# A change to a kernel

A Trainium2 kernel in Tile for eight cores. Each change is traced through the code before it is run; then its result is given, and at the end why.

## The inputs

From the reference program:

~~~python
D_MODEL = 1024
BATCH = 1
SEQ = 1024
DEPTH = 1
HEAD_DIM = 64
SWA_Q_HEADS = 8
SWA_KV_HEADS = 2
SWA_GROUP = SWA_Q_HEADS // SWA_KV_HEADS
WINDOW = 128
SWA_BLOCK = 128
DIFF_HEADS = 4
DIFF_QBLOCK = 128
ROPE_THETA = 10000.0
N_EXPERTS = 32
TOP_K = 4
D_FF = D_MODEL
SWIGLU_LIMIT = 7.0
SWIGLU_ALPHA = 1.702
MOE_BLOCK = 128
RMS_EPS = 1e-5
SWA_Q_W = SWA_Q_HEADS * HEAD_DIM
SWA_KV_W = SWA_KV_HEADS * HEAD_DIM
DIFF_QK_W = DIFF_HEADS * 2 * HEAD_DIM
DIFF_V_W = DIFF_HEADS * 2 * HEAD_DIM
IN_SPLITS = (SWA_Q_W, SWA_KV_W, SWA_KV_W, DIFF_QK_W, DIFF_QK_W, DIFF_V_W, D_MODEL, D_MODEL)
IN_WIDTH = sum(IN_SPLITS)
kernel_name = "hybrid_swa_sink_diffattn_gated_moe"
_drawn_inputs = setup_float32
def setup_float32(seed: int = 0) -> dict:
    key = jax.random.key(0)
    ks = jax.random.split(key, 22)
    n = lambda k, shape, s: jax.random.normal(k, shape, jnp.float32) * s
    L, D, E, F = DEPTH, D_MODEL, N_EXPERTS, D_FF
    return {
        "x": n(ks[0], (BATCH, SEQ, D), 1.0),
        "attn_norm_g": 1.0 + n(ks[1], (L, D), 0.01),
        "w_in": n(ks[2], (L, D, IN_WIDTH), D ** -0.5),
        "b_in": n(ks[3], (L, IN_WIDTH), 0.02),
        "swa_sinks": n(ks[4], (L, SWA_Q_HEADS), 0.5),
        "diff_lambda_q1": n(ks[5], (L, HEAD_DIM), 0.1),
        "diff_lambda_k1": n(ks[6], (L, HEAD_DIM), 0.1),
        "diff_lambda_q2": n(ks[7], (L, HEAD_DIM), 0.1),
        "diff_lambda_k2": n(ks[8], (L, HEAD_DIM), 0.1),
        "diff_subln_g": 1.0 + n(ks[9], (L, 2 * HEAD_DIM), 0.01),
        "w_swa_out": n(ks[10], (L, SWA_Q_W, D), SWA_Q_W ** -0.5),
        "w_diff_out": n(ks[11], (L, DIFF_V_W, D), DIFF_V_W ** -0.5),
        "w_o": n(ks[12], (L, D, D), D ** -0.5),
        "ffn_norm_g": 1.0 + n(ks[13], (L, D), 0.01),
        "router_w": n(ks[14], (L, D, E), D ** -0.5),
        "router_b": n(ks[15], (L, E), 0.01),
        "w1": n(ks[16], (L, E, D, 2 * F), D ** -0.5),
        "b1": n(ks[17], (L, E, 2 * F), 0.01),
        "w2": n(ks[18], (L, E, F, D), F ** -0.5),
        "b2": n(ks[19], (L, E, D), 0.01),
        "final_norm_g": 1.0 + n(ks[20], (D,), 0.01),
    }
def setup_float32(seed=0):
    import zlib
    import numpy as np
    out = dict(_drawn_inputs(seed))
    spreads = {}
    factors = {'swa_sinks': 7.391,
     'diff_lambda_q1': 29.08,
     'diff_subln_g': 7.894,
     'b1': 8.0,
     'b2': 46.537,
     'final_norm_g': 200.0,
     'ffn_norm_g': 2.922,
     'router_b': 8.872}
    for name, (base, spread) in spreads.items():
        noise = np.random.default_rng([zlib.crc32(name.encode()), seed]).standard_normal(out[name].shape)
        drawn = base * np.exp(spread * noise) if base else spread * noise
        out[name] = __import__('jax').numpy.asarray(drawn.astype(out[name].dtype))
    for name, factor in factors.items():
        out[name] = (out[name] * factor).astype(out[name].dtype)
    return out
def setup_inputs():
    return {k: jnp.asarray(v).astype(jnp.bfloat16) for k, v in setup_float32(0).items()}
~~~

## The kernel

This version passes the check below. Parts that the changes do not touch are left out, as marked.

~~~python
import math
import ml_dtypes
import numpy as np
import concourse.bass as bass
from concourse import mybir
F32 = mybir.dt.float32
BF16 = mybir.dt.bfloat16
FP16 = mybir.dt.float16
U32 = mybir.dt.uint32
I32 = mybir.dt.int32
ACT = mybir.ActivationFunctionType
ALU = mybir.AluOpType
AX = mybir.AxisListType
SEQ = 1024
D = 1024
# ... lines 16 to 30 stand in the diff
    inv = 10000.0 ** (-np.arange(0, 64, 2, dtype=np.float32) / 64)
    ang = pos[:, None] * inv[None, :].astype(np.float32)
    c, s = np.cos(ang).T, np.sin(ang).T
    c64 = np.concatenate([c, c], 0)
    s64 = np.concatenate([-s, s], 0)
    tab = np.stack([np.concatenate([c64, c64], 0), np.concatenate([s64, s64], 0)], 1)
    return tab.astype(np.float16)
def _consts():
    i = np.arange(128)
    ident = np.eye(128)
# ... lines 41 to 44 left out
    tri = (i[:, None] < i[None, :]).astype(np.float64)
    ones = np.ones((128, 128))
    iota = np.broadcast_to(np.arange(128)[None, :], (128, 128))
    return np.concatenate([ident, perm, tri, ones, iota], 1).astype(np.float16)
# ... lines 49 to 53 left out
def _f_consts():
    p = np.arange(128)[:, None]
    thr = np.broadcast_to(np.array([128.0 * j for j in range(NT)] + [1e9])[None, :], (128, NT + 1))
    tokid = np.arange(NT)[None, :] * 128 + p
    return np.concatenate([thr, tokid, p, SEQ + p, -(SEQ + p)], 1).astype(np.float32)
def kernel(tc, ins, outs):
    nc = tc.nc
    out = outs[0]
    pid = nc.partition_id()
# ... lines 63 to 69 left out
    hdram = nc.dram_tensor("h_all", [SEQ, D], FP16)
    ydram = nc.dram_tensor("y_part", [SEQ + 128, D], BF16)
    from contextlib import ExitStack
    with ExitStack() as stk:
        cp = stk.enter_context(tc.sbuf_pool(name="consts", bufs=1))
# ... lines 75 to 84 left out
        def psC(shape):
            return psp[0].tile(shape, F32, name="psC", tag="C", bufs=nbuf["C"])
        def dep(i, on):
            if on is not None:
                tc.add_manual_dep(i.ins, on.ins.name, mybir.DependencyInfo(mybir.DependencyClass.Sync, mybir.DependencyReason.DATA), reason="prefetch order")
# ... lines 90 to 99 left out
        ident = cst[:, 0:128]
        perm = cst[:, 128:256]
        tri = cst[:, 256:384]
        ones = cst[:, 384:512]
        iota = cst[:, 512:640]
# ... lines 105 to 118 left out
        gall = cp.tile([128, NT, 32], F32, name="gall")
# ... lines 120 to 146 left out
        for h in range(2):
            hs = slice(h * 512, (h + 1) * 512)
            xn = wk.tile([128, 512], FP16, name="xn", tag="xn")
            nc.vector.scalar_tensor_tensor(xn[:], xl[:, hs], r1[:, 0:1], gat[:, hs], op0=ALU.mult, op1=ALU.mult)
            for k in range(4):
                nc.tensor.transpose(tp[:, h * 512 + k * 128 : h * 512 + (k + 1) * 128], xn[:, k * 128 : (k + 1) * 128], ident)
            nc.scalar.copy(hm[:].rearrange("p k c -> p (k c)")[:, hs], tp[:, hs])
        with tc.collective(replica_groups=GROUPS, shared_outs=[hA[:]], sems=2) as cc:
            incs = []
            for h in range(2):
                ks = slice(4 * h, 4 * h + 4)
# ... lines 158 to 160 left out
        mark = ap.tile([128, 1], FP16, name="mark")
        after_ag = nc.vector.tensor_copy(mark[:], hA[:, 7, 7, 127:128])
        bqf = ap.tile([128, 2], F32, name="bqf")
        dep(nc.vector.tensor_scalar(bqf[:, 0:1], bqk[:, 0:1], 0.125, None, op0=ALU.mult), after_ag)
        dep(nc.vector.tensor_copy(bqf[:, 1:2], bqk[:, 1:2]), after_ag)
        tab = ap.tile([128, 2, SEQ], FP16, name="tab")
        dep(nc.sync.dma_start(out=tab[:], in_=tab_d[:, :, :]), after_ag)
        dep(nc.sync.dma_start(out=wvg[:, :, 0:128], in_=wcols(1792 + (pid // 2) * 128, 128)), after_ag)
        dep(nc.sync.dma_start(out=wvg[:, :, 128:192], in_=wcols(640 + (pid // 4) * 64, 64)), after_ag)
        dep(nc.sync.dma_start(out=wvg[:, :, 192:320], in_=wcols(2304 + pid * 128, 128)), after_ag)
        dep(nc.sync.dma_start(out=wvg[:, :, 320:448], in_=wcols(3328 + pid * 128, 128)), after_ag)
# ... lines 172 to 177 left out
        dep(nc.gpsimd.dma_start(out=sink[:], in_=ins["swa_sinks"][0, bass.ds(pid, 1)].partition_broadcast(128)), after_ag)
        lamv = mp.tile([128, 4, 64], BF16, name="lamv")
        for i, k in enumerate(("diff_lambda_q1", "diff_lambda_q2", "diff_lambda_k1", "diff_lambda_k2")):
            dep(nc.gpsimd.dma_start(out=lamv[:, i, :], in_=ins[k][0].partition_broadcast(128)), after_ag)
        fc = cp.tile([128, 2 * NT + 4], F32, name="fc")
        dep(nc.gpsimd.dma_start(out=fc[:], in_=tok_d[:, :]), after_ag)
        thr = fc[:, 0 : NT + 1]
        tokid = fc[:, NT + 1 : 2 * NT + 1]
        prow = fc[:, 2 * NT + 1 : 2 * NT + 2]
        dum = fc[:, 2 * NT + 2 : 2 * NT + 3]
        ndum = fc[:, 2 * NT + 3 : 2 * NT + 4]
        sinkf = ap.tile([128, 1], F32, name="sinkf")
        nc.vector.tensor_copy(sinkf[:], sink[:])
        half = pid % 2
        w1t, w2t = {}, {}
        pend = []
        after = [after_ag]
        def big(**kw):
            i = nc.sync.dma_start(**kw)
# ... lines 197 to 213 stand in the diff
        wo = mp.tile([128, 8, D], BF16, name="wo")
        wsd = mp.tile([128, 8, D], BF16, name="wsd")
        big(out=wsd[:, 0:4, :], in_=ins["w_swa_out"][0].rearrange("(k p) c -> p k c", p=128))
        big(out=wsd[:, 4:8, :], in_=ins["w_diff_out"][0].rearrange("(k p) c -> p k c", p=128))
        for i in range(2):
            big(out=wo[:, i * 4 : (i + 1) * 4, :], in_=ins["w_o"][0, i * 512 : (i + 1) * 512, :].rearrange("(k p) c -> p k c", p=128))
        gsub = mp.tile([128, 128], BF16, name="gsub")
        dep(nc.gpsimd.dma_start(out=gsub[:], in_=ins["diff_subln_g"][0].partition_broadcast(128)), after_ag)
        gfin = cp.tile([128, D], BF16, name="gfin")
# ... lines 223 to 229 left out
        dep(nc.gpsimd.dma_start(out=ydram[:, :].rearrange("(t p) f -> p t f", p=128), in_=zt[:].to_broadcast([128, 9, D])), after_ag)
# ... lines 231 to 235 left out
        for k2 in range(2):
            for i, w in enumerate((wq, wkk)):
# ... lines 238 to 240 left out
        for i in range(2):
            pa = pas[i]
            q0 = ap.tile([128, SEQ], FP16, name=f"q0_{i}", tag="q0")
            qr = ap.tile([128, SEQ], FP16, name=f"qr_{i}")
            pr = psA()
            for h in range(2):
                hs = slice(h * 512, (h + 1) * 512)
                nc.scalar.activation(q0[:, hs], pa[:, hs], ACT.Identity, bias=bqf[:, i : i + 1], scale=(0.125 if i == 0 else 1.0))
                nc.tensor.matmul(pr[:, hs], lhsT=perm, rhs=q0[:, hs], start=True, stop=True)
                ta = wk.tile([128, 512], FP16, name="ta", tag="ta")
                nc.vector.tensor_tensor(ta[:], q0[:, hs], tab[:, 0, hs], op=ALU.mult)
                tb = wk.tile([128, 512], FP16, name="tb", tag="tb")
                nc.vector.tensor_tensor(tb[:], pr[:, hs], tab[:, 1, hs], op=ALU.mult)
                nc.vector.tensor_tensor(qr[:, hs], ta[:], tb[:], op=ALU.add)
            qk.append(qr)
        qT, kT = qk
        qx = ap.tile([65, SEQ], FP16, name="qx")
        kx = ap.tile([65, SEQ], FP16, name="kx")
# ... lines 259 to 261 left out
        V = ap.tile([128, NT, 194], FP16, name="V")
# ... lines 263 to 276 left out
        def maxima(n):
            kn = (n + 1) * 128
            S = psA()
# ... lines 280 to 312 left out
        for n in range(NT):
            nc.tensor.matmul(pm[0:65, n * 128 : (n + 1) * 128], lhsT=nmz[:, n, :], rhs=ident, start=True, stop=True)
# ... lines 315 to 317 left out
        for n in range(NT):
            nc.tensor.matmul(pm[0:1, n * 128 : (n + 1) * 128], lhsT=nmb[:, 8 + n : 9 + n], rhs=ident, start=True, stop=True)
        nc.vector.tensor_copy(nmr[:, 0:512], pm[0:1, 0:512])
        nc.scalar.copy(nmr[:, 512:1024], pm[0:1, 512:1024])
        es = ap.tile([128, 8], F32, name="es")
        nc.scalar.activation(es[:], nmb[:, 8:16], ACT.Exp, bias=sinkf[:, 0:1])
        snd = ap.tile([128, NT, 192], FP16, name="snd")
        rcv = mp.tile([128, NT, 192], FP16, name="rcv")
        one1 = ones[0:1, :]
        PT, PT2 = [], []
        for j in range(NT):
            q0_, w_ = j * 128, (NT - j) * 128
            S = psA()
            for c0 in range(0, w_, 512):
                c1 = min(w_, c0 + 512)
                nc.tensor.matmul(S[:, c0:c1], lhsT=kx[:, q0_ : q0_ + 128], rhs=qx[:, q0_ + c0 : q0_ + c1], start=True, stop=(c0 > 0))
                if c0 == 0:
                    nc.tensor.matmul(S[:, 0:128], lhsT=ident, rhs=mTcp[:, 0:128], start=False, stop=True)
            P = ap.tile([128, w_], FP16, name=f"PT{j}")
# ... lines 337 to 342 left out
            nc.tensor.matmul(S2[:, 0:w2_], lhsT=ident, rhs=mTcp[:, 0:w2_], start=False, stop=True)
            P = ap.tile([128, w2_], FP16, name=f"PS{j}")
# ... lines 345 to 348 left out
            if u == 0:
                po = psC([128, 2, 194])
# ... lines 351 to 354 left out
            if u == 1:
                nn = slice(n - 1, n + 1)
                den = wk.tile([128, 2, 2], F32, name="den", tag="den")
                nc.vector.tensor_copy(den[:, :, 0], po[:, :, 128])
                nc.vector.tensor_tensor(den[:, :, 1], po[:, :, 193], es[:, nn], op=ALU.add)
                nc.vector.reciprocal(den[:], den[:])
                nc.vector.tensor_tensor(snd[:, nn, 0:128], po[:, :, 0:128], den[:, :, 0:1].to_broadcast([128, 2, 128]), op=ALU.mult)
                nc.vector.tensor_tensor(snd[:, nn, 128:192], po[:, :, 129:193], den[:, :, 1:2].to_broadcast([128, 2, 64]), op=ALU.mult)
        with tc.collective(replica_groups=GROUPS, shared_outs=[rcv[:]], sems=1) as cc:
            (rs_,) = cc.sems
# ... lines 365 to 371 stand in the diff
        mark2 = mq.tile([128, 1], FP16, name="mark2")
# ... lines 373 to 379 stand in the diff
        dep(nc.gpsimd.dma_start(out=b2s[:], in_=ins["b2"][0]), after_a2a)
        wp2a = stk.enter_context(tc.sbuf_pool(name="wexp3", bufs=1, reuse_waits="tile"))
        after[0] = after_a2a
        pend.clear()
        load_expert(wp, 2, 2)
        load_expert(wp2a, 3, 3)
        lp = mq.tile([128, 2, 64], F32, name="lp")
        nc.vector.tensor_tensor(lp[:], lamv[:, 0:2, :], lamv[:, 2:4, :], op=ALU.mult)
        ls = mq.tile([128, 2], F32, name="ls")
        nc.vector.tensor_reduce(ls[:], lp[:], axis=AX.X, op=ALU.add)
        le = mq.tile([128, 2], F32, name="le")
        nc.scalar.activation(le[:], ls[:], ACT.Exp)
        nlam = mq.tile([128, 1], F32, name="nlam")
        nc.vector.tensor_tensor(nlam[:], le[:, 1:2], le[:, 0:1], op=ALU.subtract)
# ... lines 394 to 410 stand in the diff
        osw = mq.tile([128, 512], FP16, name="osw")
        nc.vector.tensor_copy(osw[:].rearrange("p (r f) -> p r f", r=8), rcv[:, :, 128:192])
        obq = mq.tile([128, 128], F32, name="obq", tag="obq", bufs=2)
        oss = mq.tile([128, 4], F32, name="oss")
        for h in range(4):
            nc.scalar.activation(obq[:], ob[:, h, :], ACT.Square, accum_out=oss[:, h : h + 1])
        orr = rstd_of(mq, oss[:], 128, 4, "on")
        obn = mq.tile([128, 4, 128], FP16, name="obn")
        for h in range(4):
            nc.vector.scalar_tensor_tensor(obn[:, h, :], ob[:, h, :], orr[:, h : h + 1], gs8[:], op0=ALU.mult, op1=ALU.mult)
        tp = psB()
        for j in range(4):
            nc.tensor.transpose(tp[:, j * 128 : (j + 1) * 128], osw[:, j * 128 : (j + 1) * 128], ident)
        oT = mq.tile([128, 1024], FP16, name="oT")
        nc.scalar.copy(oT[:, 0:512], tp[:, 0:512])
        tp = psB()
        for j in range(4):
            nc.tensor.transpose(tp[:, j * 128 : (j + 1) * 128], obn[:, j, :], ident)
        nc.scalar.copy(oT[:, 512:1024], tp[:, 0:512])
        mT = mq.tile([128, 1024], FP16, name="mT")
        for h in range(2):
            hs = slice(h * 512, (h + 1) * 512)
            rr_ = slice(4 * h, 4 * h + 4)
# ... lines 434 to 437 left out
            m1 = mq.tile([128, 4, 128], F32, name="m1", tag="m1", bufs=2)
            nc.vector.tensor_tensor(m1[:], pya[:, 0:512].rearrange("p (r f) -> p r f", r=4), sgr[:, rr_, 0:128], op=ALU.mult)
            m2 = mq.tile([128, 4, 128], F32, name="m2", tag="m2", bufs=2)
            nc.vector.tensor_tensor(m2[:], pya[:, 512:1024].rearrange("p (r f) -> p r f", r=4), sgr[:, rr_, 128:256], op=ALU.mult)
            mb_ = mq.tile([128, 4, 128], FP16, name="mb_", tag="mb_", bufs=2)
            nc.vector.tensor_tensor(mb_[:], m1[:], m2[:], op=ALU.add)
            tp = psB()
            for k in range(4):
                nc.tensor.transpose(tp[:, k * 128 : (k + 1) * 128], mb_[:, k, :], ident)
            nc.scalar.copy(mT[:, hs], tp[:, 0:512])
        po = psA()
        ss2 = mq.tile([128, 2], F32, name="ss2")
        sq = mq.tile([128, D], BF16, name="sq")
        for h in range(2):
            hs = slice(h * 512, (h + 1) * 512)
            for k in range(8):
                nc.tensor.matmul(po[:, hs], lhsT=mT[:, k * 128 : (k + 1) * 128], rhs=wo[:, k, hs], start=(k == 0), stop=(k == 7))
            nc.vector.tensor_tensor(x2[:, hs], po[:, hs], xl[:, hs], op=ALU.add)
            nc.scalar.activation(sq[:, hs], x2[:, hs], ACT.Square, accum_out=ss2[:, h : h + 1])
        ssx = mq.tile([128, 1], F32, name="ssx")
        nc.vector.tensor_tensor(ssx[:], ss2[:, 0:1], ss2[:, 1:2], op=ALU.add)
        r2 = rstd_of(mq, ssx[:], D, 1, "n2")
        h2b = mq.tile([128, D], FP16, name="h2b")
        h2T = mq.tile([128, D], FP16, name="h2T")
        pl = psC([128, 32])
        tp = psB()
        for h in range(2):
            hs = slice(h * 512, (h + 1) * 512)
            nc.vector.scalar_tensor_tensor(h2b[:, hs], x2[:, hs], r2[:, 0:1], gff[:, hs], op0=ALU.mult, op1=ALU.mult)
            for k in range(4 * h, 4 * h + 4):
                nc.tensor.transpose(tp[:, k * 128 : (k + 1) * 128], h2b[:, k * 128 : (k + 1) * 128], ident)
# ... lines 469 to 471 left out
        lg = mq.tile([128, 32], F32, name="lg")
        nc.vector.tensor_tensor(lg[:], pl[:], rb[:], op=ALU.add)
        t8 = mq.tile([128, 8], F32, name="t8")
        nc.vector.max(t8[:], lg[:])
        nmx = mq.tile([128, 1], F32, name="nmx")
        nc.vector.tensor_scalar(nmx[:], t8[:, 0:1], -1.0, None, op0=ALU.mult)
        ex = mq.tile([128, 32], F32, name="ex")
        nc.scalar.activation(ex[:], lg[:], ACT.Exp, bias=nmx[:, 0:1])
        em = mq.tile([128, 32], F32, name="em")
        es4 = mq.tile([128, 1], F32, name="es4")
        nc.vector.scalar_tensor_tensor(em[:], lg[:], t8[:, 3:4], ex[:], op0=ALU.is_ge, op1=ALU.mult, accum_out=es4[:])
        re4 = mq.tile([128, 1], F32, name="re4")
        nc.vector.reciprocal(re4[:], es4[:])
        G = mq.tile([128, 32], F32, name="G")
        nc.vector.tensor_scalar(G[:], em[:], re4[:, 0:1], None, op0=ALU.mult)
        with tc.collective(replica_groups=GROUPS, shared_outs=[gall[:], hdram[:, :]], sems=2) as cc:
            sa, sb = cc.sems
            ib = cc.remote_dma_broadcast_einops(hdram[:, :], h2b[:], remote_sem=sb, repeat="R p f -> S (R p) f")
            ia = cc.remote_dma_broadcast_einops(gall[:], G[:], remote_sem=sa, repeat="R p f -> S p R f")
            cc.wait_inc(sa, ia, acquire=[gall[:]])
            cc.wait_inc(sb, ib, acquire=[hdram[:, :]])
        Gb = mq.tile([128, 32], FP16, name="Gb")
        nc.vector.tensor_copy(Gb[:], G[:])
        tpg = psB()
        nc.tensor.transpose(tpg[0:32, 0:128], Gb[:], ident)
        GT = mq.tile([32, 128], FP16, name="GT")
# ... lines 498 to 501 left out
        nc.vector.tensor_tensor(x2[:], x2[:], pb[:], op=ALU.add)
        fstk.close()
        wp2 = stk.enter_context(tc.sbuf_pool(name="wexp2", bufs=1, reuse_waits="tile"))
        mstk = stk.enter_context(ExitStack())
        dp = mstk.enter_context(tc.sbuf_pool(name="disp", bufs=1))
        mk = mstk.enter_context(tc.sbuf_pool(name="moe", bufs=2))
        pstk.close()
# ... lines 509 to 515 stand in the diff
        nc.tensor.matmul(pp[:], lhsT=tri, rhs=mb[:], start=True, stop=False)
        for kt in range(NT - 1):
            n = NT - 1 - kt
            nc.tensor.matmul(pp[:, :, kt + 1 :], lhsT=ones, rhs=mb[:, :, kt : kt + 1].to_broadcast([128, NE, n]), start=False, stop=(kt == NT - 2))
        pc = psC([128, NE])
        for kt in range(NT):
# ... lines 522 to 568 stand in the diff
            xgt = mk.tile([128, D], FP16, name="xgt", tag=tag, bufs=bufs)
            last_g[0] = nc.gpsimd.indirect_dma_start(
                out=xgt[:], out_offset=None, in_=hdram[:, :],
                in_offset=bass.IndirectOffsetOnAxis(ap=ix, axis=0),
            )
            return xgt
        def up(xgt, tag, bufs=2):
            xT = mk.tile([128, 8, 128], FP16, name="xT", tag=tag, bufs=bufs)
            tp = psB()
            for k in range(8):
                nc.tensor.transpose(tp[:, k * 128 : (k + 1) * 128], xgt[:, k * 128 : (k + 1) * 128], ident)
            nc.scalar.copy(xT[:].rearrange("p k c -> p (k c)"), tp[:])
            return xT
        sgb = dp.tile([128, 1], F32, name="sgb")
        nc.vector.memset(sgb[:], 7.0 * 1.702)
        def glu(aT, j, rg, sgm, ud):
            tt = mk.tile([128, 128], F32, name="tt", tag="tt")
            nc.vector.scalar_tensor_tensor(tt[:], ud[:], -6.0, sgm[:], op0=ALU.max, op1=ALU.mult)
            nc.vector.scalar_tensor_tensor(aT[:, j, :], rg[:], -7.0, tt[:], op0=ALU.add, op1=ALU.mult)
        def first(key, b1v, xT):
            aT = mk.tile([128, 4, 128], FP16, name="aT", tag="aT")
            fin = []
            for j in range(4):
                pg = psC([128, 2, 128])
                for i in range(2):
                    for k in range(8):
                        nc.tensor.matmul(pg[:, i, :], lhsT=w1t[key][:, k, i * 512 + j * 128 : i * 512 + (j + 1) * 128], rhs=xT[:, k, :], start=(k == 0), stop=(k == 7))
                rg = mk.tile([128, 128], F32, name="rg", tag="rg", bufs=3)
                nc.scalar.activation(rg[:], pg[:, 0, :], ACT.Relu, bias=b1v(j), scale=-1.0)
                sgm = mk.tile([128, 128], F32, name="sgm", tag="sgm", bufs=3)
                nc.scalar.activation(sgm[:], rg[:], ACT.Sigmoid, bias=sgb[:, 0:1], scale=-1.702)
                ud = mk.tile([128, 128], F32, name="ud", tag="ud", bufs=3)
                nc.vector.tensor_scalar(ud[:], pg[:, 1, :], b1v(4 + j), 8.0, op0=ALU.add, op1=ALU.min)
                fin.append((rg, sgm, ud))
                if j > 0:
                    glu(aT, j - 1, *fin[j - 1])
            glu(aT, 3, *fin[3])
            return aT
        def second(key, aT, gcol, icol):
            py = psA()
            for k in range(4):
                for h in range(2):
                    nc.tensor.matmul(py[:, h * 512 : (h + 1) * 512], lhsT=aT[:, k, :], rhs=w2t[key][:, k, h * 512 : (h + 1) * 512], start=(k == 0), stop=(k == 3))
            ys = mk.tile([128, D], BF16, name="ys", tag="ys")
            nc.scalar.mul(ys[:, 0:512], py[:, 0:512], gcol)
            nc.vector.tensor_scalar(ys[:, 512:1024], py[:, 512:1024], gcol, None, op0=ALU.mult)
            nc.gpsimd.indirect_dma_start(
                out=ydram[:, :],
                out_offset=bass.IndirectOffsetOnAxis(ap=icol, axis=0),
                in_=ys[:],
                in_offset=None,
                compute_op=ALU.add,
            )
        xg = {}
        def pre(e, b):
            xg[e, b] = gather(idxg[:, e, b : b + 1], f"xg{b}")
            return last_g[0]
        with tc.manual_schedule(engines={mybir.EngineType.PE, mybir.EngineType.DVE, mybir.EngineType.Activation, mybir.EngineType.Pool}):
            nc.vector.scalar_tensor_tensor(posm[:], pp[:], 1.0, mb[:], op0=ALU.add, op1=ALU.mult)
# ... lines 628 to 635 stand in the diff
            pre(0, 1)
            ro[1] = onehot(1)
            index(1, ro[1])
            pre(1, 0)
            after[0] = pre(1, 1)
# ... lines 641 to 722 stand in the diff
                    load_expert(wp, 6 + e, e)
# ... lines 724 to 730 stand in the diff
                if o + 2 < NO:
                    xo[o + 2] = gather(its[o + 2][1][:, 1:2], f"xg{o % 2}")
                aT = first(key, lambda j: bo[:, j : j + 1], xT)
                xn_ = up(xo[o + 1], f"xT{(o + 1) % 2}") if o + 1 < NO else None
                second(key, aT, t[:, 3:4], u[:, 2:3])
                with tc.If(nov > o + 1):
                    if o + 1 < NO:
# ... lines 738 to 744 stand in the diff
                            nc.vector.tensor_scalar(ctr[:], ctr[:], 1.0, None, op0=ALU.add)
                            load_expert(wp, "ol", 0, row=er, ld=nc.sync.dma_start)
                            aT = first("ol", lambda j: bo[:, j : j + 1], up(gather(u[:, 1:2], "roh"), "xTl", 1))
                            second("ol", aT, t[:, 3:4], u[:, 2:3])
            with tc.If(nov > 0):
                over(0, xTo)
# ... lines 751 to 753 left out
        nc.vector.tensor_copy(identb[:], ident)
# ... lines 755 to 763 left out
        py = psA()
        for h in range(2):
            hs = slice(h * 512, (h + 1) * 512)
            for r in range(NT):
                nc.tensor.matmul(py[:, hs], lhsT=identb[:], rhs=yr[h][:, r, :], start=(r == 0), stop=(r == NT - 1))
            nc.vector.tensor_tensor(x2[:, hs], x2[:, hs], py[:, hs], op=ALU.add)
            nc.scalar.activation(sq[:, hs], x2[:, hs], ACT.Square, accum_out=ss3[:, h : h + 1])
        ssy = ep.tile([128, 1], F32, name="ssy")
        nc.vector.tensor_tensor(ssy[:], ss3[:, 0:1], ss3[:, 1:2], op=ALU.add)
# ... lines 773 to 775 left out
        for h in range(2):
            hs = slice(h * 512, (h + 1) * 512)
            nc.vector.scalar_tensor_tensor(fo[h][:], x2[:, hs], r3[:, 0:1], gfin[:, hs], op0=ALU.mult, op1=ALU.mult)
# ... lines 779 to 784 left out
~~~

## The check

Each version is built for the chip and then run in the instruction-level simulator with its race detector on. The run must end, and the outputs must be finite and agree with the reference within bounds. A version can fail by a data race, a semaphore race, a deadlock, NaN or inf, wrong values, a read of memory that it has not written, or a refusal by the build. The simulator fills memory that was never written with NaN and refuses most reads of bytes that still belong to an earlier tile. Tile gives a tile its slot at its first write; tiles of one tag take their slots in the order in which the code first writes them, while other ready work may be reordered; a deadlock over slots is found when the kernel is built.

## Change 1, to the kernel above

~~~diff
--- before.py
+++ after.py
@@ -16,15 +16,14 @@
 NT = 8
 EPS = 1e-5
 NE = 8
+NX = 32
 NEG = -1.0e30
 GROUPS = [list(range(8))]
 def input_shard_spec():
     ax = ("core_a", "core_b", "hbm")
     return {
         "x": (None, ax, None),
-        "w1": (None, ax[:2], None, None),
-        "b1": (None, ax[:2], None),
-        "w2": (None, ax[:2], ax[2], None),
+        "w2": (None, None, ax[2], None),
     }
 def _tables():
     pos = np.arange(SEQ, dtype=np.float32)
@@ -197,17 +196,19 @@
             dep(i, pend[-2] if len(pend) >= 2 else after[0])
             pend.append(i)
             return i
+        own = (pid // 2) * NE
         def load_expert(pool, key, slot, row=None, ld=big):
             w1t[key] = pool.tile([128, 8, 1024], BF16, name=f"w1_{key}", tag=f"w1_{slot}")
             w2t[key] = pool.tile([128, 4, 1024], BF16, name=f"w2_{key}", tag=f"w2_{slot}")
             w1d, w2d = ins["w1"][0], ins["w2"][0]
+            rs = bass.ds(own + key if row is None else row, 1)
             for i in range(2):
                 cs = bass.ds(i * 1024 + half * 512, 512)
-                src = (w1d[key][:, cs] if row is None else w1d[bass.ds(row, 1), :, cs].rearrange("a d c -> (a d) c")).rearrange("(k p) c -> p k c", p=128)
+                src = w1d[rs, :, cs].rearrange("a d c -> (a d) c").rearrange("(k p) c -> p k c", p=128)
                 for u in range(2):
                     us = slice(u * 4, u * 4 + 4)
                     ld(out=w1t[key][:, us, i * 512 : (i + 1) * 512], in_=src[:, us, :])
-            src = (w2d[key] if row is None else w2d[bass.ds(row, 1)].rearrange("a d c -> (a d) c")).rearrange("(k p) c -> p k c", p=128)
+            src = w2d[rs].rearrange("a d c -> (a d) c").rearrange("(k p) c -> p k c", p=128)
             for u in range(2):
                 us = slice(u * 2, u * 2 + 2)
                 ld(out=w2t[key][:, us, :], in_=src[:, us, :])
@@ -365,7 +366,7 @@
             inc = cc.remote_dma_broadcast_einops(rcv[:], snd[:], remote_sem=rs_, rearrange="R P S F -> S P R F")
             cc.wait_inc(rs_, inc, acquire=[rcv[:]])
         keep = psA()
-        for i in range(32):
+        for i in range(12):
             nc.tensor.matmul(keep[:, 0:512], lhsT=ident, rhs=PT[0][:, 0:512], start=True, stop=True)
         astk.close()
         mq = fstk.enter_context(tc.sbuf_pool(name="mixs", bufs=1, side="right"))
@@ -373,7 +374,7 @@
         after_a2a = nc.vector.tensor_copy(mark2[:], rcv[:, 7, 191:192])
         gff = mq.tile([128, D], BF16, name="gff")
         dep(nc.gpsimd.dma_start(out=gff[:], in_=ins["ffn_norm_g"][0].partition_broadcast(128)), after_a2a)
-        b1r = mq.tile([NE, 1024], BF16, name="b1r")
+        b1r = mq.tile([NX, 1024], BF16, name="b1r")
         for i in range(2):
             dep(nc.gpsimd.dma_start(out=b1r[:, i * 512 : (i + 1) * 512], in_=ins["b1"][0][:, bass.ds(i * 1024 + half * 512, 512)]), after_a2a)
         b2s = mq.tile([32, D], BF16, name="b2s")
@@ -394,17 +395,19 @@
         nc.vector.tensor_scalar(nlam[:], nlam[:], -lam_init, None, op0=ALU.add)
         gs8 = mq.tile([128, 128], F32, name="gs8")
         nc.vector.tensor_scalar(gs8[:], gsub[:], 1.0 - lam_init, None, op0=ALU.mult)
+        b1x = cp.tile([128, 8, NX], F32, name="b1x")
         b1f = cp.tile([128, 8, NE], F32, name="b1f")
-        b1h = mq.tile([NE, 1024], F32, name="b1h")
+        b1h = mq.tile([NX, 1024], F32, name="b1h")
         nc.vector.tensor_copy(b1h[:], b1r[:])
-        identf = mq.tile([NE, NE], F32, name="identf")
-        nc.vector.tensor_copy(identf[:], ident[0:NE, 0:NE])
+        identf = mq.tile([NX, NX], F32, name="identf")
+        nc.vector.tensor_copy(identf[:], ident[0:NX, 0:NX])
         tpb = psA()
         for j in range(8):
-            nc.tensor.transpose(tpb[:, j * NE : (j + 1) * NE], b1h[:, j * 128 : (j + 1) * 128], identf[:])
-        nc.vector.tensor_copy(b1f[:].rearrange("p j e -> p (j e)"), tpb[:, 0 : 8 * NE])
-        nc.vector.tensor_scalar(b1f[:, 4:8, :], b1f[:, 4:8, :], 1.0, None, op0=ALU.add)
-        nc.vector.tensor_scalar(b1f[:, 0:4, :], b1f[:, 0:4, :], -1.0, 7.0, op0=ALU.mult, op1=ALU.add)
+            nc.tensor.transpose(tpb[:, j * NX : (j + 1) * NX], b1h[:, j * 128 : (j + 1) * 128], identf[:])
+        nc.vector.tensor_copy(b1x[:].rearrange("p j e -> p (j e)"), tpb[:, 0 : 8 * NX])
+        nc.vector.tensor_scalar(b1x[:, 4:8, :], b1x[:, 4:8, :], 1.0, None, op0=ALU.add)
+        nc.vector.tensor_scalar(b1x[:, 0:4, :], b1x[:, 0:4, :], -1.0, 7.0, op0=ALU.mult, op1=ALU.add)
+        nc.vector.tensor_copy(b1f[:], b1x[:, :, bass.ds(own, NE)])
         rd = rcv[:].rearrange("p (h c) f -> p h c f", c=2)
         ob = mq.tile([128, 4, 128], F32, name="ob")
         nc.vector.scalar_tensor_tensor(ob[:], rd[:, :, 1, 0:128], nlam[:, 0:1], rd[:, :, 0, 0:128], op0=ALU.mult, op1=ALU.add)
@@ -509,7 +512,7 @@
         psp[0] = pstk.enter_context(tc.psum_pool(name="psm", bufs=2))
         nbuf.update(A=1, C=4)
         g4 = dp.tile([128, NE, NT], F32, name="g4")
-        nc.vector.tensor_copy(g4[:], gall[:, :, bass.ds((pid // 2) * NE, NE)].rearrange("p t e -> p e t"))
+        nc.vector.tensor_copy(g4[:], gall[:, :, bass.ds(own, NE)].rearrange("p t e -> p e t"))
         mb = dp.tile([128, NE, NT], FP16, name="mb")
         nc.vector.tensor_scalar(mb[:], g4[:], 0.0, None, op0=ALU.is_gt)
         pp = psC([128, NE, NT])
@@ -522,47 +525,34 @@
             nc.tensor.matmul(pc[:], lhsT=ones, rhs=mb[:, :, kt], start=(kt == 0), stop=(kt == NT - 1))
         cnt = dp.tile([128, NE], F32, name="cnt")
         posm = dp.tile([128, NE, NT], F32, name="posm")
-        ge = dp.tile([128, NE, NT, NT + 1], F32, name="ge")
-        bsum = dp.tile([128, NE, NT], F32, name="bsum")
+        ge = dp.tile([128, NE, NT, 3], F32, name="ge")
         rr = dp.tile([128, NE, NT], F32, name="rr")
-        boh = dp.tile([128, NE, NT, NT], F32, name="boh")
-        bv2 = dp.tile([128, NE, NT, NT, 2], FP16, name="bv2")
-        idxf = dp.tile([128, NE, NT], F32, name="idxf")
-        idxd = dp.tile([128, NE, NT], F32, name="idxd")
-        gate = dp.tile([128, NE, NT], F32, name="gate")
+        boh = dp.tile([128, NE, NT, 2], F32, name="boh")
+        bv2 = dp.tile([128, NE, NT, 2, 2], FP16, name="bv2")
+        idxd = dp.tile([128, NE, 2], F32, name="idxd")
+        gate = dp.tile([128, NE, 2], F32, name="gate")
         idxg = dp.tile([128, NE, 2], U32, name="idxg")
         idxs = dp.tile([128, NE, 2], U32, name="idxs")
-        val = dp.tile([128, NE, NT], F32, name="val")
-        rb_ = dp.tile([128, NT], F32, name="rb_")
-        def prep(e0, e1):
-            ne = e1 - e0
-            es = slice(e0, e1)
-            nk = ne * NT
-            def fl(t):
-                return t[:, es].rearrange("p e t -> p (e t)")
-            gev = ge[:, es].rearrange("p e t b -> p (e t) b")
-            nc.vector.tensor_tensor(gev, fl(posm).unsqueeze(2).to_broadcast([128, nk, NT + 1]), thr.unsqueeze(1).to_broadcast([128, nk, NT + 1]), op=ALU.is_ge)
-            nc.vector.tensor_reduce(fl(bsum), gev[:, :, 1:NT], axis=AX.X, op=ALU.add)
-            nc.vector.scalar_tensor_tensor(fl(rr), fl(bsum), -128.0, fl(posm), op0=ALU.mult, op1=ALU.add)
-            bo = boh[:, es].rearrange("p e t b -> p (e t) b")
-            nc.vector.tensor_tensor(bo, gev[:, :, 0:NT], gev[:, :, 1 : NT + 1], op=ALU.subtract)
-            for e in range(e0, e1):
-                nc.vector.tensor_tensor(bv2[:, e, :, :, 0], boh[:, e], tokid.unsqueeze(2).to_broadcast([128, NT, NT]), op=ALU.mult)
-            nc.vector.tensor_tensor(bv2[:, es].rearrange("p e t b v -> p (e t) b v")[:, :, :, 1], bo, fl(g4).unsqueeze(2).to_broadcast([128, nk, NT]), op=ALU.mult)
+        val = dp.tile([128, NE, 2], F32, name="val")
+        rb_ = dp.tile([128, 2], F32, name="rb_")
         def onehot(e):
-            prep(e, e + 1)
+            pe, gv = posm[:, e, :], ge[:, e]
+            nc.vector.tensor_tensor(gv, pe.unsqueeze(2).to_broadcast([128, NT, 3]), thr[:, 0:3].unsqueeze(1).to_broadcast([128, NT, 3]), op=ALU.is_ge)
+            nc.vector.scalar_tensor_tensor(rr[:, e], gv[:, :, 1], -128.0, pe, op0=ALU.mult, op1=ALU.add)
+            nc.vector.tensor_tensor(boh[:, e], gv[:, :, 0:2], gv[:, :, 1:3], op=ALU.subtract)
+            nc.vector.tensor_tensor(bv2[:, e, :, :, 0], boh[:, e], tokid.unsqueeze(2).to_broadcast([128, NT, 2]), op=ALU.mult)
+            nc.vector.tensor_tensor(bv2[:, e, :, :, 1], boh[:, e], g4[:, e].unsqueeze(2).to_broadcast([128, NT, 2]), op=ALU.mult)
             roh = mk.tile([128, NT, 128], FP16, name="roh", tag="roh")
             for kt in range(NT):
                 nc.vector.tensor_scalar(roh[:, kt, :], iota, rr[:, e, kt : kt + 1], None, op0=ALU.is_equal)
             return roh
         def index(e, roh):
-            pi = psC([128, NT, 2])
+            pi = psC([128, 2, 2])
             for kt in range(NT):
                 nc.tensor.matmul(pi[:], lhsT=roh[:, kt, :], rhs=bv2[:, e, kt], start=(kt == 0), stop=(kt == NT - 1))
-            nc.vector.tensor_copy(idxg[:, e, :], pi[:, 0:2, 0])
-            nc.vector.tensor_copy(idxf[:, e, :], pi[:, :, 0])
+            nc.vector.tensor_copy(idxg[:, e, :], pi[:, :, 0])
             nc.vector.tensor_tensor(idxd[:, e, :], pi[:, :, 0], val[:, e, :], op=ALU.add)
-            nc.vector.tensor_copy(idxs[:, e, :], idxd[:, e, 0:2])
+            nc.vector.tensor_copy(idxs[:, e, :], idxd[:, e, :])
             nc.vector.tensor_scalar(gate[:, e, :], pi[:, :, 1], -1.0, None, op0=ALU.mult)
         last_g = [None]
         def gather(ix, tag="xg", bufs=2):
@@ -628,8 +618,8 @@
             nc.vector.tensor_scalar(posm[:], posm[:], -1.0, None, op0=ALU.add)
             ro = {0: onehot(0)}
             nc.vector.tensor_copy(cnt[:], pc[:])
-            nc.vector.tensor_scalar(rb_[:], thr[:, 0:NT], prow[:, 0:1], None, op0=ALU.add)
-            nc.vector.tensor_tensor(val[:], cnt[:].unsqueeze(2).to_broadcast([128, NE, NT]), rb_[:].unsqueeze(1).to_broadcast([128, NE, NT]), op=ALU.is_gt)
+            nc.vector.tensor_scalar(rb_[:], thr[:, 0:2], prow[:, 0:1], None, op0=ALU.add)
+            nc.vector.tensor_tensor(val[:], cnt[:].unsqueeze(2).to_broadcast([128, NE, 2]), rb_[:].unsqueeze(1).to_broadcast([128, NE, 2]), op=ALU.is_gt)
             nc.vector.tensor_scalar(val[:], val[:], ndum[:, 0:1], dum[:, 0:1], op0=ALU.mult, op1=ALU.add)
             index(0, ro[0])
             pre(0, 0)
@@ -641,82 +631,146 @@
             pend.clear()
             for e in range(4, 6):
                 load_expert(wp2, e, e)
-            jb = dp.tile([128, NE, NT], F32, name="jb")
-            nc.vector.tensor_tensor(jb[:], cnt[:].unsqueeze(2).to_broadcast([128, NE, NT]), thr[:, 0:NT].unsqueeze(1).to_broadcast([128, NE, NT]), op=ALU.is_gt)
             nbi = dp.tile([128, NE], I32, name="nbi")
-            nc.vector.tensor_copy(nbi[:], jb[:, :, 1])
+            nc.vector.tensor_scalar(nbi[:], cnt[:], 128.0, None, op0=ALU.is_gt)
             two = [nc.values_load(nbi[0:1, e : e + 1], min_val=0, max_val=1) for e in range(NE)]
             xT0 = up(xg[0, 0], "xT0")
             ro[2] = onehot(2)
-            NB2 = NT - 2
-            NJ = NE * NB2
-            ordm = dp.tile([128, NJ], F32, name="ordm")
-            eov = dp.tile([128, NE, NB2], F32, name="eov")
-            nc.vector.tensor_copy(eov[:], iota[:, 0:NE].unsqueeze(2).to_broadcast([128, NE, NB2]))
-            act = dp.tile([128, NJ], F32, name="act")
-            nc.vector.tensor_copy(act[:].rearrange("p (e b) -> p e b", e=NE), jb[:, :, 2:NT])
+            NO = 4
+            NW = 48
+            gx = gall[:].rearrange("p t e -> p e t")
+            mx = dp.tile([128, NX, NT], FP16, name="mx")
+            ovp = dp.tile([128, NX, NT], F32, name="ovp")
+            cx = dp.tile([128, NX], F32, name="cx")
+            jx = dp.tile([128, NX, NT], F32, name="jx")
+            nbx = dp.tile([128, NX], F32, name="nbx")
+            nov_x = dp.tile([128, NX], F32, name="nov_x")
+            cums = [dp.tile([128, 16 + NX], F32, name=f"cum{i}") for i in range(2)]
+            stx = dp.tile([128, NX], F32, name="stx")
+            lev = dp.tile([128, 4], F32, name="lev")
+            cap = dp.tile([128, 4, NW], F32, name="cap")
+            tot = dp.tile([128, NW], F32, name="tot")
+            few = dp.tile([128, NW], F32, name="few")
+            wst = dp.tile([128, 1], F32, name="wst")
+            npr = dp.tile([128, 4], F32, name="npr")
+            spr = dp.tile([128, 4], F32, name="spr")
+            mine = dp.tile([128, 4], F32, name="mine")
             novi = dp.tile([128, 1], I32, name="novi")
-            def order():
-                cur = act
-                sft = 1
-                while sft < NJ:
-                    nx = dp.tile([128, NJ], F32, name=f"cum{sft}")
-                    nc.vector.tensor_copy(nx[:, 0:sft], cur[:, 0:sft])
-                    nc.vector.tensor_tensor(nx[:, sft:], cur[:, sft:], cur[:, 0 : NJ - sft], op=ALU.add)
-                    cur = nx
-                    sft *= 2
-                nc.vector.tensor_tensor(ordm[:], cur[:], act[:], op=ALU.mult)
-                nc.vector.tensor_scalar(ordm[:], ordm[:], -1.0, None, op0=ALU.add)
-                nc.vector.tensor_copy(novi[:], cur[:, NJ - 1 : NJ])
-            om = ordm[:].rearrange("p (e b) -> p e b", e=NE)
+            og = dp.tile([128, NO], F32, name="og")
+            bvo = dp.tile([128, NT, 3], FP16, name="bvo")
+            for c in cums:
+                nc.gpsimd.memset(c[:, 0:16], 0.0)
+            nc.gpsimd.memset(spr[:, 0:1], 0.0)
+            nc.gpsimd.memset(bvo[:, :, 2], 1.0)
+            nc.gpsimd.tensor_copy(bvo[:, :, 0], tokid)
+            ce = cums[1][:, 16:]
+            def counts():
+                nc.vector.tensor_scalar(mx[:], gx, 0.0, None, op0=ALU.is_gt)
+                pp = psC([128, NX, NT])
+                nc.tensor.matmul(pp[:], lhsT=tri, rhs=mx[:], start=True, stop=False)
+                for kt in range(NT - 1):
+                    n = NT - 1 - kt
+                    nc.tensor.matmul(pp[:, :, kt + 1 :], lhsT=ones, rhs=mx[:, :, kt : kt + 1].to_broadcast([128, NX, n]), start=False, stop=(kt == NT - 2))
+                pc = psC([128, NX])
+                for kt in range(NT):
+                    nc.tensor.matmul(pc[:], lhsT=ones, rhs=mx[:, :, kt], start=(kt == 0), stop=(kt == NT - 1))
+                return pp, pc
+            def order(pp, pc):
+                nc.vector.tensor_copy(cx[:], pc[:])
+                nc.vector.scalar_tensor_tensor(ovp[:], pp[:], 1.0, mx[:], op0=ALU.add, op1=ALU.mult)
+                nc.vector.tensor_tensor(jx[:], cx[:].unsqueeze(2).to_broadcast([128, NX, NT]), thr[:, 0:NT].unsqueeze(1).to_broadcast([128, NX, NT]), op=ALU.is_gt)
+                nc.vector.tensor_reduce(nbx[:], jx[:], axis=AX.X, op=ALU.add)
+                nc.vector.tensor_scalar(nov_x[:], nbx[:], -2.0, 0.0, op0=ALU.add, op1=ALU.max)
+                nc.vector.tensor_copy(cums[0][:, 16:], nov_x[:])
+                nc.vector.tensor_scalar(nbx[:], nbx[:], 2.0, 1.0, op0=ALU.min, op1=ALU.max)
+                nc.vector.tensor_reduce(lev[:], nbx[:].rearrange("p (q e) -> p q e", q=4), axis=AX.X, op=ALU.add)
+                for i in range(5):
+                    a, b = cums[i % 2], cums[(i + 1) % 2]
+                    nc.vector.tensor_tensor(b[:, 16:], a[:, 16:], a[:, 16 - (1 << i) : 16 + NX - (1 << i)], op=ALU.add)
+                nc.vector.tensor_tensor(stx[:], ce, nov_x[:], op=ALU.subtract)
+                nc.vector.tensor_scalar(stx[:], stx[:], 128.0, -257.0, op0=ALU.mult, op1=ALU.add)
+                nc.vector.tensor_tensor(ovp[:], ovp[:], stx[:].unsqueeze(2).to_broadcast([128, NX, NT]), op=ALU.add)
+                nc.vector.tensor_scalar(lev[:], lev[:], 9.0, None, op0=ALU.max)
+                nc.vector.tensor_tensor(cap[:], iota[:, 0:NW].unsqueeze(1).to_broadcast([128, 4, NW]), lev[:].unsqueeze(2).to_broadcast([128, 4, NW]), op=ALU.subtract)
+                nc.vector.tensor_scalar(cap[:], cap[:], 0.0, None, op0=ALU.max)
+                nc.vector.tensor_reduce(tot[:], cap[:].rearrange("p q w -> p w q"), axis=AX.X, op=ALU.add)
+                nc.vector.tensor_scalar(few[:], tot[:], cums[1][:, 15 + NX : 16 + NX], None, op0=ALU.is_lt)
+                nc.vector.tensor_reduce(wst[:], few[:], axis=AX.X, op=ALU.add)
+                nc.vector.tensor_scalar(npr[:], lev[:], -1.0, wst[:, 0:1], op0=ALU.mult, op1=ALU.add)
+                nc.vector.tensor_scalar(npr[:], npr[:], 0.0, None, op0=ALU.max)
+                for q in range(3):
+                    nc.vector.tensor_tensor(spr[:, q + 1 : q + 2], spr[:, q : q + 1], npr[:, q : q + 1], op=ALU.add)
+                nc.vector.tensor_copy(mine[:, 0:1], spr[:, bass.ds(pid // 2, 1)])
+                nc.vector.tensor_copy(mine[:, 1:2], npr[:, bass.ds(pid // 2, 1)])
+                nc.vector.tensor_tensor(mine[:, 2:3], cums[1][:, 15 + NX : 16 + NX], mine[:, 0:1], op=ALU.subtract)
+                nc.vector.tensor_tensor(mine[:, 3:4], mine[:, 2:3], mine[:, 1:2], op=ALU.min)
+                nc.vector.tensor_scalar(novi[:], mine[:, 3:4], 0.0, None, op0=ALU.max)
+                nc.vector.tensor_scalar(og[:], iota[:, 0:NO], mine[:, 0:1], None, op0=ALU.add)
             def item_e(o, tag):
                 t = dp.tile([128, 4], F32, name=f"it{tag}", tag=f"it{tag}")
-                junk = dp.tile([128, NE, NB2], F32, name=f"jk{tag}", tag="jk")
-                nc.vector.scalar_tensor_tensor(junk[:], om, o, eov[:], op0=ALU.is_equal, op1=ALU.mult, accum_out=t[:, 0:1])
+                junk = dp.tile([128, NX], F32, name=f"jk{tag}", tag="jk")
+                nc.vector.tensor_scalar(junk[:], ce, o, None, op0=ALU.is_le)
+                nc.vector.tensor_reduce(t[:, 0:1], junk[:], axis=AX.X, op=ALU.add)
+                nc.vector.tensor_scalar(t[:, 0:1], t[:, 0:1], NX - 1.0, None, op0=ALU.min)
                 u = dp.tile([128, 3], U32, name=f"iu{tag}", tag=f"iu{tag}")
                 nc.vector.tensor_copy(u[:, 0:1], t[:, 0:1])
-                er = nc.values_load(u[0:1, 0:1].bitcast(I32), engines=(mybir.EngineType.SP,), min_val=0, max_val=NE - 1)
+                er = nc.values_load(u[0:1, 0:1].bitcast(I32), engines=(mybir.EngineType.SP,), min_val=0, max_val=NX - 1)
                 return t, u, er
             def item(o, tag, t, u):
-                for i, tab in enumerate((idxf[:, :, 2:NT], idxd[:, :, 2:NT], gate[:, :, 2:NT])):
-                    junk = dp.tile([128, NE, NB2], F32, name=f"jk{tag}", tag="jk")
-                    nc.vector.scalar_tensor_tensor(junk[:], om, o, tab, op0=ALU.is_equal, op1=ALU.mult, accum_out=t[:, i + 1 : i + 2])
-                nc.vector.tensor_copy(u[:, 1:3], t[:, 1:3])
-                sel = dp.tile([128, NE], F32, name=f"is{tag}", tag="is")
-                nc.vector.tensor_scalar(sel[:], eov[:, :, 0], t[:, 0:1], None, op0=ALU.is_equal)
-                bm = dp.tile([128, 8, NE], F32, name=f"ib{tag}", tag="ib")
-                nc.vector.tensor_tensor(bm[:], b1f[:], sel[:].unsqueeze(1).to_broadcast([128, 8, NE]), op=ALU.mult)
+                sel = dp.tile([128, NX], F32, name=f"is{tag}", tag="is")
+                nc.vector.tensor_scalar(sel[:], iota[:, 0:NX], t[:, 0:1], None, op0=ALU.is_equal)
+                big3 = dp.tile([128, NT, NX], F32, name=f"ib{tag}", tag="ib")
+                rg8 = dp.tile([128, 2, NT], F32, name=f"ig{tag}", tag="ig")
                 bo = dp.tile([128, 8], F32, name=f"io{tag}", tag=f"io{tag}")
-                nc.vector.tensor_reduce(bo[:], bm[:], axis=AX.X, op=ALU.add)
+                selb = sel[:].unsqueeze(1).to_broadcast([128, 8, NX])
+                for src, dst in ((ovp[:].rearrange("p e t -> p t e"), rg8[:, 0]), (gall[:], rg8[:, 1]), (b1x[:], bo[:])):
+                    nc.vector.tensor_tensor(big3[:], src, selb, op=ALU.mult)
+                    nc.vector.tensor_reduce(dst, big3[:], axis=AX.X, op=ALU.add)
+                m128 = dp.tile([128, 1], F32, name=f"im{tag}", tag="im")
+                nc.vector.tensor_scalar(m128[:], o, -128.0, None, op0=ALU.mult)
+                nc.vector.tensor_scalar(rg8[:, 0], rg8[:, 0], m128[:, 0:1], None, op0=ALU.add)
+                nc.vector.tensor_copy(bvo[:, :, 1], rg8[:, 1])
+                roh = mk.tile([128, NT, 128], FP16, name="roh", tag="roh")
+                for kt in range(NT):
+                    nc.vector.tensor_scalar(roh[:, kt, :], iota, rg8[:, 0, kt : kt + 1], None, op0=ALU.is_equal)
+                pi = psC([128, 3])
+                for kt in range(NT):
+                    nc.tensor.matmul(pi[:], lhsT=roh[:, kt, :], rhs=bvo[:, kt, :], start=(kt == 0), stop=(kt == NT - 1))
+                nc.vector.tensor_copy(u[:, 1:2], pi[:, 0:1])
+                nc.vector.tensor_scalar(t[:, 1:2], pi[:, 2:3], ndum[:, 0:1], dum[:, 0:1], op0=ALU.mult, op1=ALU.add)
+                nc.vector.tensor_tensor(t[:, 2:3], pi[:, 0:1], t[:, 1:2], op=ALU.add)
+                nc.vector.tensor_copy(u[:, 2:3], t[:, 2:3])
+                nc.vector.tensor_scalar(t[:, 3:4], pi[:, 1:2], -1.0, None, op0=ALU.mult)
                 return bo
-            NO = 4
             def slot_pool(sl):
                 return wp if sl < 3 else (wp2a if sl == 3 else wp2)
             xo, its = {}, {}
             for e in range(NE):
-                if e == 6:
-                    for o in range(NO):
-                        t, u, er = ites[o]
-                        its[o] = t, u, item(float(o), str(o), t, u)
                 aT = first(e, lambda j: b1f[:, j, e : e + 1], xT0)
                 xT1 = up(xg[e, 1], "xT1")
+                if e == 0:
+                    ppx = counts()
+                if 3 <= e < 3 + NO:
+                    o = e - 3
+                    t, u, er = ites[o]
+                    its[o] = t, u, item(og[:, o : o + 1], str(o), t, u)
+                with tc.If(two[e] > 0):
+                    aT1 = first(e, lambda j: b1f[:, j, e : e + 1], xT1)
+                    second(e, aT1, gate[:, e, 1:2], idxs[:, e, 1:2])
                 if e + 2 < NE:
                     index(e + 2, ro[e + 2])
                     pre(e + 2, 0)
                     pre(e + 2, 1)
-                if e + 1 < NE:
-                    xT0 = up(xg[e + 1, 0], "xT0")
                 if e >= NE - 2:
                     o = e - NE + 2
                     xo[o] = gather(its[o][1][:, 1:2], f"xg{o % 2}")
+                if e + 1 < NE:
+                    xT0 = up(xg[e + 1, 0], "xT0")
                 second(e, aT, gate[:, e, 0:1], idxs[:, e, 0:1])
-                with tc.If(two[e] > 0):
-                    aT = first(e, lambda j: b1f[:, j, e : e + 1], xT1)
-                    second(e, aT, gate[:, e, 1:2], idxs[:, e, 1:2])
                 if e == 0:
-                    order()
+                    order(*ppx)
                 if e == 1:
-                    ites = [item_e(float(o), str(o)) for o in range(NO)]
+                    ites = [item_e(og[:, o : o + 1], str(o)) for o in range(NO)]
                 if e + 3 < NE:
                     ro[e + 3] = onehot(e + 3)
                 if e < 2:
@@ -724,7 +778,7 @@
                 elif e < 2 + NO:
                     load_expert(slot_pool(e), f"o{e - 2}", e, row=ites[e - 2][2])
             xTo = up(xo[0], "xT0")
-            nov = nc.values_load(novi[0:1, 0:1], min_val=0, max_val=NJ)
+            nov = nc.values_load(novi[0:1, 0:1], min_val=0, max_val=NW)
             def over(o, xT):
                 key = f"o{o}"
                 t, u, bo = its[o]
@@ -738,7 +792,7 @@
                         over(o + 1, xn_)
                     else:
                         ctr = dp.tile([128, 1], F32, name="ctr")
-                        nc.vector.memset(ctr[:], float(NO))
+                        nc.vector.tensor_scalar(ctr[:], mine[:, 0:1], float(NO), None, op0=ALU.add)
                         with tc.For_i(NO, nov, 1) as i:
                             t, u, er = item_e(ctr[:, 0:1], "l")
                             bo = item(ctr[:, 0:1], "l", t, u)
~~~

### Trace

**Step 1. Hunks in order.**
- Constants: `NX = 32`. `w1` and `b1` lose their shard axes and `w2` keeps only `ax[2]`.
- `load_expert`: the row is `own + key` or a register, for `w1d`, `w2d`, tags `w1_{slot}`, `w2_{slot}`.
- `keep`: 32 matmuls become 12.
- `b1r`, `b1h`, `identf` go to 32 rows. New `b1x` [128,8,32]; `b1f` is sliced from it.
- `g4` uses `own`.
- `onehot`/`index`: two blocks per expert; `ge` has 3 thresholds; `pi` is [128,2,2].
- `rb_`, `val`: two columns.
- `counts`, `order`, `item_e`, `item`: overflow blocks of all 32 experts are shared over four core pairs. Tags C, roh, jk, is, ib, ig, im.
- The expert loop moves the `If` ahead of the main `second`, and the `xo` gather ahead of `up`.
- `nov` bound is `NW`; `ctr` starts at `mine[:, 0:1] + 4`.

**Step 2. Weight rows.** `own` is 0, 8, 16 or 24, so `own + key` ends at 31, inside 32. `w1d[rs, :, cs]` is [1,1024,512], flattened to [1024,512], then [128,8,512]; `us` takes four of the eight. The highest `cs` is 1024+512..2047. `w2` has 512 local rows, giving [128,4,1024]. Columns of `w1` follow `half`, and rows of `w2` follow the `hbm` axis as in the kept spec. The register-row form stood in the code already for `row`.

**Step 3. Bias.** `b1` is [32,2048], so each DMA fills [32,512] of `b1r`. Eight fp32 transposes of [32,128] land in `tpb[:, 0:256]`, 1024 bytes, within one bank. None accumulates, and the Trainium skill (PSUM) says that clearing bits leaves data in place. `b1x` gets +1 and 7−x before `b1f[:]` copies [128,8,8] at `own`. All are written before use.

**Step 4. Two-block index.** Thresholds are 0, 128, 256. Position 5: gv=(1,0,0), rr=5, boh=(1,0). Position 130: gv=(1,1,0), rr=2, boh=(0,1). Position 300: gv=(1,1,1), rr=172, outside iota 0..127. Unassigned −1: rr=−1, no match. The matmul output [128,2,2] matches `bv2[:, e, kt]`. An empty slot gives 0 + (SEQ+p), the dummy row. `nbi` is 1 exactly above 128 tokens. Token ids to 1023 are exact in FP16.

**Step 5. Global counts.** `mx` is [128,32,8], and `pp` is 256 fp32, 1024 bytes. `start=True` covers all 256 columns; later matmuls add to `kt+1:`, 32×7 down to 32×1 columns. `order` makes `ovp` = pos+1 or 0, `nbx` = number of 128-blocks (0..8), and `nov_x = max(nbx-2,0)`.

Prefix: shifts 1, 2, 4, 8, 16 read from `16 - (1<<i)`. The last starts at column 0, and the pads are zeroed by `nc.gpsimd.memset(c[:, 0:16], 0.0)`. The buffers go 0→1→0→1→0→1, so `ce = cums[1][:, 16:]` is the right one. The total is column 47, `15 + NX`.

**Step 6. Overflow position.** `stx` = 128·start − 257, so `ovp` = pos − 256 + 128·start. For item o, subtracting 128·o leaves 0..127 exactly for block o−start. Example: start 3, o=4, position 390: 390−256+384−512=6. Unassigned: 128·(start−o)−257 is negative. Positions below 256 are negative too. An o past the total clamps to expert 31, and its rows come out below 0, so only dummies result.

**Step 7. Division among pairs.** `cap` = max(w−lev,0), `tot` sums over four pairs, and `wst` is the first w with enough capacity because `tot` rises with w. At w=47 and lev ≤ 16, capacity is at least 124, above any possible total. `spr` column 0 is memset, columns 1..3 are written by the q loop. `mine` columns 0..3 are each written before read. Clipping at the remaining total and at zero makes the ranges disjoint and complete. Does a core own what a foreign item needs? `hdram`, `gall`, `b1x` and the weights hold all tokens or experts, and `ydram` parts are summed over eight cores by the `yr` matmuls, so it does.

**Step 8. PSUM slots in tag C.** `pp` and `pc` are written at e=0 before the `If`, but are read only in `order(*ppx)` after `second`. Four slots exist. Does the `If`, with four `pg` tiles, block? A strict ring would give the third `pg` the slot of `pp`, whose readers stand later in the fixed DVE order. Tile allocates slots from those free, so the other two alternate. Each `pg` is read by Relu and `tensor_scalar` inside the block, which frees it. `index(2)` then needs one of those two. Closed by free-slot allocation; it is the tightest place.

**Step 9. Tags roh, aT, xg.** At e=3 `ro[5]` is live, waiting for `index(5)`; `item(0)` takes the other roh slot, as `ro[4]` was consumed at e=2. `onehot(6)` follows both. At e=6 no later `ro` remains. In the final loop `item`'s roh and the gather fill two slots of equal size.

`aT` lives across the `If` and `aT1` takes the second buffer; at e+1 the earlier main `aT` has been read by `second`. At e=6 `xg0` holds `xg[6,0]`, already transposed, and `xg[7,0]`, still needed; `xo[0]` takes the first. At e=7 `xg1` has `xg[6,1]` free. The moved gather needs no later instruction.

**Step 10. Weight slots.** At the end of e=2, slot 2 is reloaded with `o0`; both `first` and both `second` calls with key 2 precede it. e=5 behaves alike with slot 5. `ites` exists from e=1, and `item(3)` runs at e=6, before `over`.

**Step 11. item operands.** `big3`, the `ovp` view, `gall`, `b1x` and `selb` are all [128,8,32]. `bvo` column 0 and column 2 come from GpSimd in SBUF, column 1 from Vector before the matmul. `pi` [128,3] yields token, gate, flag; flag 1 gives −(SEQ+p)+(SEQ+p)=0. Each Vector instruction has at most one PSUM tensor, and all two-input operands start at partition 0, the same quadrant, so the Trainium skill (VectorE) on quadrant hangs is satisfied. In the loop `ctr` is incremented after `item` has read it.

**Step 12. Space.** The tiles of `dp` fall from about 10.2 KB to about 8.3 KB per partition. `cp` grows by 1 KiB and `identf` by 96 bytes; pool totals cannot be formed from the printed lines.

**Step 13. Scatter order.** Moving the `If` scatter before the main one changes only the order of additions to `ydram`. Rows within one scatter are distinct: real tokens or SEQ+p. Overlap between scatters is a tracked DRAM dependency.

**Step 14. Forecast.** No fault was followed to failure. The riskiest new access is the pair `pp`/`pc` held across the `If`; two free C slots, recycled by readers inside `first`, close it. Lesser risks are the unseen margin for the extra 1 KiB and build limits on the new register expressions. The version should pass.

Verdict before the run: it passes the check (chance of passing: 80 in 100).

### Result

The version deadlocked.

~~~text
concourse.bass_interp.DeadlockException: Deadlock detected!
Tile psC_1385 (needed by I-1383, BassTileConditionalBlock from kernel.py::757) is waiting for a slot of tag 'C' of pool 'psm' (bufs=4); only 2 of that tag's slots are held (by psC_1365, psC_1374), but this control-flow block can't start until as many are free as its body uses.
Tile w1_6_1598 (needed by I-1600, InstDMACopy from kernel.py::195) is waiting for a slot of tag 'w1_0' of pool 'wexp' (bufs=1); all of that tag's slots are held by w1_0_218.
If the tiles on a line above must be live at the same time, raise bufs= for their tag or give some of them another tag.
Core 0, ins I-1505, InstMatmult from kernel.py::552 deadlocked waiting for instruction I-1461, InstMatmult from kernel.py::585 to start in instruction I-1505
Core 0, ins I-1505, InstMatmult from kernel.py::552 deadlocked waiting for instruction I-1383, BassTileConditionalBlock from kernel.py::757 to start in instruction I-1505
Core 0, ins I-1506, InstMatmult from kernel.py::552 deadlocked waiting for instruction I-1505, InstMatmult from kernel.py::552 to start in instruction I-1506
Core 0, ins I-1506, InstMatmult from kernel.py::552 deadlocked waiting for instruction I-1461, InstMatmult from kernel.py::585 to start in instruction I-1506
Core 0, ins I-1507, InstMatmult from kernel.py::552 deadlocked waiting for instruction I-1506, InstMatmult from kernel.py::552 to start in instruction I-1507
Core 0, ins I-1509, InstMatmult from kernel.py::552 deadlocked waiting for instruction I-1461, InstMatmult from /op
~~~

## Trying a fix

The first `Tile` line names the fault: the `If` block I-1383 cannot start until as many tag `C` slots are free as its body uses. `first(e, ..., xT1)` writes four `pg` tiles and `bufs=4`, so it needs all four. At e=0 the added `ppx = counts()` before the block leaves `pp` and `pc` (psC_1365, psC_1374) live; their Vector readers in `order(*ppx)` stand after the block in fixed order. Reuse inside the body, on which step 8 relied, comes too late. `w1_6` waiting for `w1_0` follows, since the blocked body still reads key 0. The message is cut in its `Core 0` lines. One repair is to keep `pp` and `pc` from living across the block. Calling `counts()` directly after it does so, still ahead of `index`, `up` and `second`, without more PSUM.

~~~diff
--- before.py
+++ after.py
@@ -749,6 +749,4 @@
                 aT = first(e, lambda j: b1f[:, j, e : e + 1], xT0)
                 xT1 = up(xg[e, 1], "xT1")
-                if e == 0:
-                    ppx = counts()
                 if 3 <= e < 3 + NO:
                     o = e - 3
@@ -758,4 +756,6 @@
                     aT1 = first(e, lambda j: b1f[:, j, e : e + 1], xT1)
                     second(e, aT1, gate[:, e, 1:2], idxs[:, e, 1:2])
+                if e == 0:
+                    ppx = counts()
                 if e + 2 < NE:
                     index(e + 2, ro[e + 2])
~~~

All C tiles before the e=0 block now have their readers before it, so four slots can come free. Afterwards `pp`, `pc` and the `pi` of `index(2)` need three of four, and `order` releases the pair before the next `first`. In later rounds `pi` of `item` is read before the block, and `aT1` needs one of two slots. The remaining risk is a fault behind the deadlock, in the shared overflow path or the unseen space totals. Chance of passing: 83 in 100.

The patched version passed the check.

The run confirms that the deadlock is gone and that no further fault stops the check; it was not a run on a chip. The patch cures the fault for the check, with the shared overflow work kept. It gives up the place of the count matmuls ahead of the e=0 block. Calling `order(*ppx)` before the block as well would be another place to mend, untested.

## Why change 1 failed

The rule comes from the first `Tile` line of the message. Before the change, every tag C tile written ahead of the `If`, such as `pi` in `index`, also had its readers ahead of it, so all four slots could come free.

On a chip. The build stops while the instructions are being ordered, so no program exists and nothing reaches a chip.

The trace in hindsight. Step 8 reached the exact place and closed it wrongly: "Tile allocates slots from those free, so the other two alternate." That would suit straight-line code. It assumed, without checking, that it is enough if tiles inside an `If` take and return slots one at a time.

Tile schedules a conditional's contents as one discrete unit that cannot interleave with outside work. That was reason to count the body's slots at entry. Step 14 named this as the riskiest access but repeated the same closing reason.

In step 12 the printed `dp` tiles recount to 11,576 and 9,480 bytes per partition before padding, so "10.2 KB" and "8.3 KB" are both too low; the fall of about 2 KB stands, and the patched version fits. The runs showed no second fault.

To carry over. When a change adds pool tiles before a Tile `If` and a fixed order puts their readers after it, subtract those held slots from `bufs` and require the rest to cover what the block's body uses of that tag at entry. Recycling of slots inside the body does not lower that requirement here.
